# A change to a kernel

A Trainium2 kernel in Tile. Each change is traced through the code before it is run; then its result is given, and at the end why.

## The inputs

From the reference program:

~~~python
D_MODEL = 1024
BATCH = 1
SEQ = 1024
DEPTH = 2
DEC_BATCH = 8
DEC_SEQ = 16
PAST_LEN = 128
CHUNK = 64
N_LAYERS_A = DEPTH // 2
N_LAYERS_B = DEPTH - N_LAYERS_A
HEAD_DIM = 64
N_HEADS = D_MODEL // HEAD_DIM
N_KV_HEADS = 4
GROUP = N_HEADS // N_KV_HEADS
WINDOW_A = 128
LEFT_CHUNKS_A = WINDOW_A // CHUNK
LEFT_CHUNKS_B = 8
WINDOW_B = LEFT_CHUNKS_B * CHUNK
MAX_REL = 128
N_REL = 2 * MAX_REL + 1
D_FF = 4 * D_MODEL
EPS = 1e-6
NEG = -1e30
kernel_name = "yoco_chunk_stream_encoder_step"
_drawn_inputs = setup_inputs
def setup_inputs(seed: int = 0) -> dict:
    key = jax.random.key(seed)
    ks = jax.random.split(key, 24)
    nrm = lambda k, shape, scale: jax.random.normal(k, shape, jnp.float32) * scale
    len_a = min(WINDOW_A, PAST_LEN)
    len_b = min(WINDOW_B, PAST_LEN)
    qkv_w = (N_HEADS + 2 * N_KV_HEADS) * HEAD_DIM
    return {
        "x_prompt": nrm(ks[0], (BATCH, SEQ, D_MODEL), 1.0),
        "x_sample": nrm(ks[1], (DEC_BATCH, DEC_SEQ, D_MODEL), 1.0),
        "cache_k_a": nrm(ks[2], (N_LAYERS_A, DEC_BATCH, len_a, N_KV_HEADS, HEAD_DIM), 1.0),
        "cache_v_a": nrm(ks[3], (N_LAYERS_A, DEC_BATCH, len_a, N_KV_HEADS, HEAD_DIM), 1.0),
        "cache_k_b": nrm(ks[4], (DEC_BATCH, len_b, N_KV_HEADS, HEAD_DIM), 1.0),
        "cache_v_b": nrm(ks[5], (DEC_BATCH, len_b, N_KV_HEADS, HEAD_DIM), 1.0),
        "g_attn": 1.0 + nrm(ks[6], (DEPTH, D_MODEL), 0.05),
        "g_mlp": 1.0 + nrm(ks[7], (DEPTH, D_MODEL), 0.05),
        "w_qkv_a": nrm(ks[8], (N_LAYERS_A, D_MODEL, qkv_w), D_MODEL ** -0.5),
        "g_q_a": 1.0 + nrm(ks[9], (N_LAYERS_A, HEAD_DIM), 0.05),
        "g_k_a": 1.0 + nrm(ks[10], (N_LAYERS_A, HEAD_DIM), 0.05),
        "sink_a": nrm(ks[11], (N_LAYERS_A, N_HEADS), 0.5),
        "w_o_a": nrm(ks[12], (N_LAYERS_A, N_HEADS * HEAD_DIM, D_MODEL), (N_HEADS * HEAD_DIM) ** -0.5),
        "g_kv": 1.0 + nrm(ks[13], (D_MODEL,), 0.05),
        "w_kv": nrm(ks[14], (D_MODEL, 2 * N_KV_HEADS * HEAD_DIM), D_MODEL ** -0.5),
        "g_k_b": 1.0 + nrm(ks[15], (HEAD_DIM,), 0.05),
        "w_q_b": nrm(ks[16], (N_LAYERS_B, D_MODEL, N_HEADS * HEAD_DIM), D_MODEL ** -0.5),
        "g_q_b": 1.0 + nrm(ks[17], (N_LAYERS_B, HEAD_DIM), 0.05),
        "rel_bias_b": nrm(ks[18], (N_LAYERS_B, N_HEADS, N_REL), 0.5),
        "w_o_b": nrm(ks[19], (N_LAYERS_B, N_HEADS * HEAD_DIM, D_MODEL), (N_HEADS * HEAD_DIM) ** -0.5),
        "w_up": nrm(ks[20], (DEPTH, D_MODEL, D_FF), D_MODEL ** -0.5),
        "w_down": nrm(ks[21], (DEPTH, D_FF, D_MODEL), D_FF ** -0.5),
    }
def setup_inputs(seed=0):
    import zlib
    import numpy as np
    out = dict(_drawn_inputs(seed))
    spreads = {}
    factors = {'g_q_a': 4.268, 'g_q_b': 8.0, 'sink_a': 7.199}
    for name, (base, spread) in spreads.items():
        noise = np.random.default_rng([zlib.crc32(name.encode()), seed]).standard_normal(out[name].shape)
        drawn = base * np.exp(spread * noise) if base else spread * noise
        out[name] = __import__('jax').numpy.asarray(drawn.astype(out[name].dtype))
    for name, factor in factors.items():
        out[name] = (out[name] * factor).astype(out[name].dtype)
    return out
~~~

## The kernel

This version passes the check below. Parts that the changes do not touch are left out, as marked.

~~~python
from contextlib import ExitStack, nullcontext
import numpy as np
import concourse.bass as bass
import concourse.tile as tile
from concourse import mybir
F32 = mybir.dt.float32
F32R = mybir.dt.float32r
AF = mybir.ActivationFunctionType
ALU = mybir.AluOpType
AX = mybir.AxisListType
PE = mybir.EngineType.PE
P = 128
D = 1024
KC = D // P
NT = 8
ST = NT
NTILE = NT + 1
H = 16
KV = 4
G = 4
HD = 64
FF = 4096
FB = 256
# ... lines 24 to 29 stand in the diff
NREL = 257
SLOPES = [float(np.float32(2.0) ** np.float32(-8.0 * h / H)) for h in range(1, H + 1)]
C_BA = 0
C_SA = 256
C_SL2 = 544
C_SLS = 560
C_OH = 564
C_W = 568
def shape_constants():
    c = np.zeros((P, C_W), np.float32)
    q = np.arange(P)[:, None]
    k = np.arange(2 * P)[None, :]
    ba = np.abs(q + P - k).astype(np.float32)
    ba[:64, 192:256] = BIG
    ba[64:, 0:64] = BIG
    c[:, C_BA : C_BA + 256] = ba
    sa = np.full((P, 288), BIG, np.float32)
    i = np.arange(16)
    for hh in range(4):
        for b in range(2):
            r = slice(b * 64 + hh * 16, b * 64 + hh * 16 + 16)
            sa[r, b * P : (b + 1) * P] = P + i[:, None] - np.arange(P)[None, :]
            sa[r, 256 + b * 16 : 256 + b * 16 + 16] = np.abs(i[:, None] - i[None, :])
    c[:, C_SA : C_SA + 288] = sa
    s = np.array(SLOPES, np.float32)
    c[:, C_SL2 : C_SL2 + H] = s * s / HD
    c[:, C_SLS : C_SLS + KV] = s.reshape(KV, G).T[np.arange(P) % 64 // 16]
    c[:, C_OH : C_OH + G] = np.arange(P)[:, None] % 64 // 16 == np.arange(G)
    return c
def halves(t):
    return [t[:, 0:4], t[:, 4:8]]
class Build:
    def __init__(self, tc, ins, outs):
        self.tc = tc
        self.nc = tc.nc
        self.ins = ins
        self.outs = outs
    def psum(self, role, shape, name):
        pool, tag = self.roles[role]
        return pool.tile(shape, F32, tag=tag, name=name)
    def psum_pools(self, st, name, banks, roles):
        pools = {}
        for tag, (bufs, _) in banks.items():
            pools[tag] = st.enter_context(
                self.tc.tile_pool(
                    name=f"ps_{name}_{tag}", bufs=bufs, space=bass.MemoryType.PSUM,
                    reuse_waits="tile",
                )
            )
        self.roles = {r: (pools[t], t) for r, t in roles.items()}
    def pool(self, st, name, bufs=1, side=None):
        return st.enter_context(
            self.tc.tile_pool(name=name, bufs=bufs, side=side, reuse_waits="tile")
        )
    def pad(self, st, name, n, side=None):
        self.pool(st, name, side=side).tile([P, n], F32, tag="pad", name="pad")
    def split(self, hi, lo, src, hi_eng="act", lo_eng="dve"):
        nc = self.nc
        if hi_eng == "act":
            a = nc.scalar.copy(hi, src)
        elif hi_eng == "pool":
            a = nc.gpsimd.tensor_copy(hi, src)
        else:
            a = nc.vector.tensor_copy(hi, src)
        e = nc.vector if lo_eng == "dve" else nc.gpsimd
        return a, e.tensor_tensor(lo, src, hi.bitcast(F32), ALU.subtract)
    def raw(self, shape):
        self.nraw += 1
        pool, tag = self.raws[self.nraw % len(self.raws)]
        return pool.tile(shape, F32, tag=tag, name=tag, bufs=2)
    def load_block(self, dst, w, n0, g, ks=range(0, KC, 2), first=False):
        nc = self.nc
        wr = w.rearrange("(k p) n -> p k n", p=P)
        for k0 in ks:
            raw = self.raw([P, 2, 512])
            step = 1 if first else 2
            for k in range(0, 2, step):
                self.gate = nc.sync.dma_start(
                    raw[:, k : k + step], wr[:, k0 + k : k0 + k + step, n0 : n0 + 512]
                )
# ... lines 110 to 158 left out
    def q_stage1(self, work, small, ps, t, nb, fold):
# ... lines 160 to 162 left out
        qr = work.tile([P, 8, HD], F32, tag="qr", name="qr", bufs=self.qrb)
# ... lines 164 to 178 left out
    def q_stage2(self, qpool, qr, t):
        pt = self.transpose_pairs(qr, 4)
        qT = qpool.tile([P, 2, G, P], F32R, tag="qT", name="qT", bufs=2)
# ... lines 182 to 197 left out
    def stack(self, src, even, odd):
        a, b = slice(0, 64), slice(64, 128)
# ... lines 200 to 235 left out
    def k_transpose(self, ks, dst):
        a, b = slice(0, 64), slice(64, 128)
# ... lines 238 to 261 left out
    def load_halves(self, layer, half, t, a, b, e=None):
# ... lines 263 to 269 left out
    def pv_store(self, apool, pv, dst, j):
        nc = self.nc
        t = apool.tile([P, 512], F32, tag="pvt", name="pvt", bufs=2)
# ... lines 273 to 278 left out
    def pv_out(self, apool, pv, oT, j):
        nc = self.nc
        t = apool.tile([64, 2, 2, P], F32, tag="pvt", name="pvt", bufs=1)
# ... lines 282 to 290 left out
    def score_a(self, apool, small, t, j, qT, probs):
# ... lines 292 to 297 left out
        p = apool.tile([P, G, 256], F32, tag="p", name="p", bufs=self.pb)
# ... lines 299 to 335 left out
    def score_b(self, apool, small, t, j, qT, probs):
# ... lines 337 to 350 left out
        for i2 in range(0, G, 2):
# ... lines 352 to 355 left out
            elif far:
                sf = [self.psum("s", [P, 384], "ps_sf") for _ in range(2)]
# ... lines 358 to 376 left out
            for i in range(2):
                h = i2 + i
                p = apool.tile([P, 640], F32, tag="p", name="p", bufs=self.pb)
# ... lines 380 to 388 left out
                ps.append(p)
            h2 = slice(i2, i2 + 2)
# ... lines 391 to 399 left out
    def score_w(self, apool, small, t, j, qT, probs):
# ... lines 401 to 408 left out
        for i2 in range(0, G, 2):
            sl = [self.psum("s", [P, 512], "ps_s")[:, 0:W] for _ in range(2)]
# ... lines 411 to 427 left out
            for i in range(2):
                h = i2 + i
                p = apool.tile([P, 640], F32, tag="p", name="p", bufs=self.pb)
# ... lines 431 to 434 left out
                ps.append(p)
            h2 = slice(i2, i2 + 2)
# ... lines 437 to 448 left out
    def unit(self, up, small, layer, bp, j, v8, gq8, cache_k, cache_v):
# ... lines 450 to 473 left out
        if "p" in self.engs:
            yield
            a, b = slice(0, 64), slice(64, 128)
# ... lines 477 to 512 left out
        for b in range(2):
            r = slice(b * 64, b * 64 + 64)
# ... lines 515 to 527 left out
        for b in range(2):
            c = slice(b * 64, b * 64 + 64)
# ... lines 530 to 561 left out
    def wo_phase(self, layer, sx, x8, wo):
        nc = self.nc
        with ExitStack() as st:
# ... lines 565 to 568 left out
            lo, hi = slice(0, 512), slice(512, 1024)
            def O(t, z):
# ... lines 571 to 575 left out
                else:
                    xs[t] = work.tile([P, D], F32, tag="x", name="x", bufs=3)
# ... lines 578 to 592 left out
            def M(t):
                x = xs[t]
                for n in range(2) if t not in self.wo_done else ():
                    nn = slice(n * 512, n * 512 + 512)
# ... lines 597 to 617 left out
            def T(i, src):
                c = slice(i * P, i * P + P)
                for p in (0, 1, 2, 3, 4, 5, 6):
                    turn(src[p], sx[p], c, slice(0, 4))
# ... lines 622 to 626 left out
                z += t not in self.wo_done
            for n, t in enumerate(order):
                if n + 2 < NTILE:
                    O(order[n + 2], z % 2)
                    z += order[n + 2] not in self.wo_done
                M(t)
                ready.add(t)
                for f in pend:
                    f()
                pend = []
                if t == ST:
                    def sample():
                        for h in range(2):
                            turn(xs[ST][:, h * 512 : h * 512 + 512], x8, slice(0, P), slice(4 * h, 4 * h + 4))
                    pend.append(sample)
                elif (t + 4) % NT in ready:
                    i = t % 4
                    T(i, S(i))
            for f in pend:
                f()
    def combos(self, a11, a12, a21, a22, s):
        tt = self.nc.vector.tensor_tensor
        tt(s[0], a21, a22, ALU.add)
        tt(s[1], s[0], a11, ALU.subtract)
        tt(s[3], a12, s[1], ALU.subtract)
        tt(s[2], a11, a21, ALU.subtract)
    def mm3(self, ps, ah, al, bh, bl, first, last):
        mm = self.nc.tensor.matmul
        a = mm(ps, ah, bh, start=first, stop=False, skip_group_check=True)
        mm(ps, ah, bl, start=False, stop=False, skip_group_check=True)
        return a, mm(ps, al, bh, start=False, stop=last, skip_group_check=True)
    def behind(self, a, b):
        self.tc.add_manual_dep(b.ins, a.ins.name, AFTER, reason="order")
    def follow(self, a, b):
        if self.pe is not None:
            self.behind(self.pe, a)
        self.pe = b
    def up_pools(self, st, layer):
        sx = [None] * 8
        for p in (6, 2, 3, 5, 7, 4, 1, 0):
            pool = self.pool(st, f"h{p}_{layer}", side="right")
            shape = [P, KC, P] if p == 7 else [P, 4, NT // 2 * P]
            sx[p] = [pool.tile(shape, F32R, tag=f"sx{v}", name="sx") for v in range(2)]
        qp = self.pool(st, f"uq{layer}", side="right")
        rp = self.pool(st, f"ur{layer}", side="right")
        return sx[:7], sx[7], (qp, rp)
    def up_raw(self, layer, pools, b):
        rp = pools[1]
        wu = self.ins["w_up"][layer].rearrange("(h k p) n -> h p k n", h=2, p=P)
        raw = []
        for h in range(2):
            r = rp.tile([P, 4, FB], F32, tag="r", name="ru", bufs=3)
            self.nc.sync.dma_start(r, wu[h, :, :, b * FB : (b + 1) * FB])
            raw.append(r)
        return raw
    def up_first(self, layer, pools):
        tt = self.nc.gpsimd.tensor_tensor
        raw = self.up_raw(layer, pools, 0)
        q = [pools[0].tile([P, 4, FB], F32R, tag=f"q{v}", name="wq") for v in range(2)]
        self.split(q[0], q[1], raw[0], "act", "pool")
        both = pools[1].tile([P, 4, FB], F32, tag="r", name="rt", bufs=3)
        b11, b12 = raw[0][:, :, 0:P], raw[0][:, :, P:FB]
        b21, b22 = raw[1][:, :, 0:P], raw[1][:, :, P:FB]
        t = b11, both[:, :, 0:P], b12, both[:, :, P:FB]
        tt(t[0], b12, b11, ALU.subtract)
        tt(t[1], b22, t[0], ALU.subtract)
        tt(t[3], b21, t[1], ALU.subtract)
        tt(t[2], b22, b12, ALU.subtract)
        return raw, q, t
    def mlp_up(self, layer, sx, x8, rp, first):
        nc = self.nc
        tt = nc.vector.tensor_tensor
        with ExitStack() as st:
            self.psum_pools(
                st, f"up{layer}", dict(x=(2, 1), z=(2, 1), y=(2, 1), s=(1, 1), t=(1, 1)),
                dict(x="x", y="y", z="z", s="s", t="t"),
            )
            groups = [[f"t0{n}" for n in (1, 2, 0, 3)] + ["q00", "q01"], ["t11", "t12"], ["t10", "t13"], ["q10", "q11"]]
            home = {}
            for n, tags in enumerate(groups):
# ... lines 707 to 712 stand in the diff
                quad = []
                for h in range(2):
                    if h == 0 and b == 0:
# ... lines 716 to 722 stand in the diff
                    quad.append(q)
                b11, b12 = raw[0][:, :, 0:P], raw[0][:, :, P:FB]
                b21, b22 = raw[1][:, :, 0:P], raw[1][:, :, P:FB]
                t = b11, b22, b12, b21
                if b:
                    tt(t[0], b12, b11, ALU.subtract)
                    tt(t[2], b22, b12, ALU.subtract)
                    tt(t[1], b22, t[0], ALU.subtract)
                    tt(t[3], b21, t[1], ALU.subtract)
                else:
                    t = t0
                ts = [None] * 4
                for n in (1, 2, 0, 3):
                    w = take(f"t{b % 2}{n}")
                    self.split(w[:, 0], w[:, 1], t[n], lo_eng=lo)
                    ts[n] = w[:, 0], w[:, 1]
                q = lambda h, n: [quad[h][v][:, :, n * P : n * P + P] for v in range(2)]
                return quad, [q(0, 0), q(1, 0), q(1, 1), ts[3], ts[0], ts[1], ts[2]]
            def act(t, src):
                a = nc.scalar.activation(t, src, AF.Relu)
                nc.scalar.activation(t, t, AF.Square)
                return a
            def sample(quad):
                s8 = self.psum("s", [P, FB], "ps_s8")
                z = []
                for h in range(2):
                    for k in range(4):
                        kk = h * 4 + k
                        z.append(self.mm3(
                            s8, x8[0][:, kk], x8[1][:, kk], quad[h][0][:, k], quad[h][1][:, k],
                            kk == 0, kk == KC - 1,
                        ))
                self.follow(z[0][0], z[-1][1])
                h8 = hp.tile([P, FB], F32, tag="h8", name="h8")
                self.marks = [act(h8, s8)]
                return h8
            def turn(b, h8):
                t8 = self.psum("t", [P, 2, P], "ps_t8")
                for h in range(2):
                    nc.tensor.transpose(t8[:, h], h8[:, h * P : h * P + P], self.ident)
                h8t = hp.tile([P, 2, 2, P], F32R, tag="h8t", name="h8t")
                self.split(h8t[:, 0], h8t[:, 1], t8)
                nc.gpsimd.dma_start(self.h8d[b], h8t.bitcast(F32))
            def tokens(blk, quad, ws, e, c, with_sample):
                w = c.stop - c.start
                v = [z[:, c] for z in e]
                def product(ps, p, first, last):
                    (wh, wl), (sh, sl) = ws[p], sx[SIDE[p]]
                    z = [
                        self.mm3(
                            ps, wh[:, k], wl[:, k], sh[:, k, c], sl[:, k, c],
                            first and k == 0, last and k == 3,
                        )
                        for k in range(4)
                    ]
                    self.follow(z[0][0], z[-1][1])
                X = self.psum("x", [P, 512], "ps_x")[:, 0:w]
                Y = self.psum("y", [P, 512], "ps_y")[:, 0:w]
                Z = self.psum("z", [P, 512], "ps_z")[:, 0:w]
                product(X, 0, True, True)
                nc.scalar.copy(v[0], X)
                product(Z, 1, True, True)
                tt(v[0], Z, v[0], ALU.add)
                act(v[0], v[0])
                product(X, 5, False, True)
                nc.scalar.copy(v[1], X)
                if with_sample:
                    h8 = sample(quad)
                product(X, 6, False, True)
                a = nc.scalar.copy(v[3], X)
                product(Y, 4, True, True)
                b = tt(v[3], Y, v[3], ALU.add)
                if with_sample:
                    self.marks += [a, b]
                act(v[3], v[3])
                product(X, 3, False, True)
                act(v[2], X)
                if with_sample:
                    turn(blk, h8)
                product(Y, 2, False, True)
                tt(v[1], Y, v[1], ALU.add)
                act(v[1], v[1])
            def wtile(tag):
                return home[tag].tile([P, 4, FB] if tag[0] == "q" else [P, 2, 4, P], F32R, tag=tag, name="w")
# ... lines 807 to 824 stand in the diff
        wd = self.ins["w_down"][layer].rearrange("(b h p) n -> h p b n", h=2, p=P)
        with ExitStack() as st:
            self.psum_pools(st, f"dn{layer}", dict(y=(4, 1), x=(4, 1)), dict(x="x", y="y"))
            kinds = dict(
                s=([P, 2, 4, 512], F32R), w=([P, 2, 4, 512], F32R), h=([P, 4, 2, 2, P], F32R),
                r=([P, 4, 512], F32), p=([P, 4, D], F32),
            )
            homes = {}
            def fresh(tag):
                shape, dt = kinds[tag[0]]
                return homes[tag].tile(shape, dt, tag=tag, name=tag)
            slots = {}
            def place(name, *tags, side=None):
                pool = self.pool(st, f"d{name}{layer}", side=side)
                for t in tags:
                    homes[t] = pool
                    slots[t] = fresh(t)
            def take(tag):
                return slots.pop(tag) if tag in slots else fresh(tag)
            for n, tags in enumerate((("p0",), ("w2",), ("s2",), ("r5", "r6"), ("h8",), ("s1",), ("w1",), ("s0",))):
                place(f"e{n}_", *tags, side="right")
            place("a", "w0", "r1")
            place("b", "r2")
            place("c", "r3")
            place("d", "r4")
            xp = self.pool(st, f"dx{layer}")
            xs = {}
            for t in range(NT // 2, NT):
                xs[t] = xp.tile([P, D], F32, tag=f"x{t}", name="x")
            self.bias_tiles(xp)
            xp.tile([P, 504], F32, tag="pad", name="pad")
            place("g", "r0")
            yp = self.pool(st, f"dy{layer}")
            for t in (ST, 0, 1):
                xs[t] = yp.tile([P, D], F32, tag=f"x{t}", name="x")
            yp = self.pool(st, f"dz{layer}")
            for t in (2, 3):
                xs[t] = yp.tile([P, D], F32, tag=f"x{t}", name="x")
            self.pe = self.sp = None
            self.nr = 0
            def take_raw():
                self.nr += 1
                return take(f"r{RORDER[(self.nr - 1) % 7]}")
            N = [slice(0, 512), slice(512, 1024)]
            ns = NFB // 4
            count = 0
            for s in range(ns):
                b = [[None, None], [None, None]]
                svs = {}
                def load(dst, src):
                    a = nc.sync.dma_start(dst, src)
                    if s == 0:
                        if self.sp is not None:
                            self.behind(self.sp, a)
                        self.sp = a
                def load_b(h, n):
                    r = take_raw()
                    load(r, wd[h, :, s * 4 : s * 4 + 4, N[n]])
                    b[h][n] = r
                def load_s(p):
                    nonlocal count
                    z = take(f"s{count % 3}")
                    svs[p] = z, f"w{(count + (count >= 9) + (count >= 16)) % 3}"
                    count += 1
                    load(z[:, 1].bitcast(F32), self.hd[s][:, p])
                def wsplit(p, src):
                    w = take(svs[p][1])
                    self.cut = self.split(w[:, 0], w[:, 1], src)
                    return w[:, 0], w[:, 1]
                def ssplit(p):
                    z = svs[p][0]
                    self.cut = self.split(z[:, 0], z[:, 1], z[:, 1].bitcast(F32))
                    return z[:, 0], z[:, 1]
                def load_x(*ts):
                    for t in ts if s == 0 else ():
                        load(xs[t], self.xd[t])
                if layer == 0 and s == 1:
                    self.prep_bias(self.dp)
                def load_h():
                    h8 = take("h8")
# ... lines 905 to 924 left out
                def product(banks, w, sv, first, done):
                    for i in range(4):
                        c = slice(i * P, i * P + P)
# ... lines 928 to 951 left out
                X = [bank("x") for _ in range(4)]
# ... lines 953 to 969 left out
                Z = [bank("y") for _ in range(4)]
# ... lines 971 to 984 left out
                Y = [bank("y") for _ in range(4)]
# ... lines 986 to 1017 left out
    def prep_bias(self, dp):
        nc = self.nc
        with ExitStack() as st:
# ... lines 1021 to 1031 left out
            def fsrc(h, off, n, nh, hs, w):
                return bass.AP(
                    tensor=ra.tensor, offset=ra.offset + h * P * 384 + 127 + off,
                    ap=[[383, n], [hs * P * 384, nh], [1, w]],
# ... lines 1036 to 1038 left out
            for h4 in range(G):
                for b in range(2):
                    r = slice(b * 64 + h4 * 16, b * 64 + h4 * 16 + 16)
# ... lines 1042 to 1046 left out
    def load_gains(self, pool):
        nc, I = self.nc, self.ins
        g = pool.tile([5 * KC, P], F32, tag="pvt", name="g", bufs=1)
# ... lines 1050 to 1068 left out
    def run(self):
        nc, tc = self.nc, self.tc
        I = self.ins
# ... lines 1072 to 1078 left out
        with ExitStack() as top:
            cp = self.pool(top, "const")
            self.pad(top, "edge", 104, "right")
            dp = top.enter_context(tc.tile_pool(name="dram", bufs=1, space=bass.MemoryType.DRAM))
# ... lines 1083 to 1099 left out
            self.oTd = [
                [
                    [dram([P, 2 if t < NT and CFG[l]["o2"] else 1, 4, P], f"oTd{l}_{b}_{t}")
# ... lines 1103 to 1109 left out
            self.hd = [dram([P, 7, 4, 512], f"hd{n}") for n in range(NFB // 4)]
            self.h8d = [dram([P, 2, 2, P], f"h8d{n}") for n in range(NFB)]
            self.qT8d = [[dram([P, 512], f"qT8d{l}_{j}") for j in range(KV)] for l in range(2)]
# ... lines 1113 to 1122 left out
            for layer in range(2):
                with ExitStack() as st:
# ... lines 1125 to 1135 left out
                    with ExitStack() as more:
                        self.wa.append(self.pool(more, f"wb{layer}"))
                        wo = self.attention(layer)
                    sx, x8, rp = self.up_pools(st, layer)
                    first = self.up_first(layer, rp)
                    self.wo_phase(layer, sx, x8, wo)
                    low.close()
                    self.mlp_up(layer, sx, x8, rp, first)
                self.mlp_down(layer, y if layer else lambda t: self.xd[t])
    def sinks(self, ring):
        nc, I = self.nc, self.ins
# ... lines 1147 to 1161 left out
    def attention(self, layer):
        nc, I = self.nc, self.ins
# ... lines 1164 to 1179 left out
        with ExitStack() as st:
# ... lines 1181 to 1192 left out
            self.scratch = lambda s, d, n: work.tile(s, d, tag="scr", name=n, bufs=2)
# ... lines 1194 to 1206 left out
            def X(t):
                if A and t == ST:
                    xr[t] = apool.tile([P, D], F32, tag="qT", name="x", bufs=2)
                elif A:
                    xr[t] = work.tile([P, D], F32, tag="x", name="x", bufs=2)
                elif t == ST:
                    nb = cfg["bias_bufs"]
                    x = ring.tile([P, G, 256], F32, tag="biasB", name="x", bufs=nb)
# ... lines 1215 to 1218 left out
            def N(t, at="h"):
# ... lines 1220 to 1224 left out
                elif at == "p" and A:
                    hh = apool.tile([P, 2, 4, P], F32R, tag="p", name="hh", bufs=cfg["p_bufs"])
                    hl = apool.tile([P, 2, 4, P], F32R, tag="p", name="hl", bufs=cfg["p_bufs"])
                    hh, hl = ([z[:, 0], z[:, 1]] for z in (hh, hl))
                elif at == "pt":
                    hh = [apool.tile([P, 4, P], F32R, tag="pth", name="hh") for _ in range(2)]
                    hl = [apool.tile([P, 4, P], F32R, tag="ptl", name="hl") for _ in range(2)]
                else:
                    n = cfg["p_bufs"]
                    hh = [apool.tile([P, 4, P], F32R, tag="p", name="hh", bufs=n) for _ in range(2)]
                    hl = [apool.tile([P, 4, P], F32R, tag="p", name="hl", bufs=n) for _ in range(2)]
# ... lines 1236 to 1241 left out
            def spill(t):
                for z in range(2):
                    c = slice(4 * z, 4 * z + 4)
# ... lines 1245 to 1255 left out
            def chunks(t, w, done, role):
                ps = []
                def chunk(k):
                    if k == 0:
                        ps.append(self.psum(role, [P, 512], "ps_mm"))
# ... lines 1261 to 1277 left out
            def Q1(t, nb, role="m"):
                def done(ps):
                    qss[t] = self.q_stage1(work, small, ps, t, nb, A)
                return chunks(t, lambda: wq[nb], done, role)
# ... lines 1282 to 1317 left out
            def V(g, fills=()):
# ... lines 1319 to 1327 left out
                for i, (get, *r) in enumerate(l):
                    if not cfg["sf"]:
                        pend.append((self.p_split(apool, get), *r))
                    for _ in range(-(-ns * i // n), -(-ns * (i + 1) // n)):
                        next(scores, None)
                    if cfg["sf"]:
                        pend.append((self.p_split(apool, get), *r))
# ... lines 1335 to 1350 left out
            def WO(t, half):
# ... lines 1352 to 1357 left out
                elif kind == 1:
                    oh = work.tile([P, 4, P], F32R, tag="qr", name="oh", bufs=self.qrb)
                    ol = work.tile([P, 4, P], F32R, tag="qr", name="ol", bufs=self.qrb)
# ... lines 1361 to 1365 left out
                if home == "x":
                    xt = work.tile([P, D], F32, tag="x", name="xo", bufs=2)
# ... lines 1368 to 1375 left out
                def chunk(i):
# ... lines 1377 to 1380 left out
                    nn = slice(n * 512, n * 512 + 512)
# ... lines 1382 to 1387 left out
            def bias_b(j):
                b = ring.tile([P, G, 256], F32, tag="biasB", name="biasB", bufs=cfg["bias_bufs"])
# ... lines 1390 to 1396 left out
            wq = {}
# ... lines 1398 to 1437 left out
            if 1 not in psp:
                wq[0] = self.wslot()
                self.load_block(wq[0], wq_src, 0, gq)
# ... lines 1441 to 1457 left out
            if 1 in psp:
                wq[0] = self.wslot()
                for k0 in range(0, KC, 2):
                    self.load_split(wq[0], 1, [k0, k0 + 1])
# ... lines 1462 to 1479 left out
            for _ in range(cfg["la"] - 2):
# ... lines 1481 to 1509 left out
            def load(n, i):
                if n == 0:
                    if i == 0:
                        wq[1] = self.wslot()
                    if 2 not in psp:
                        self.load_block(wq[1], wq_src, 512, gq, [2 * i])
                    else:
                        self.load_split(wq[1], 2, [2 * i, 2 * i + 1])
# ... lines 1518 to 1565 left out
            for _ in u_prev:
# ... lines 1567 to 1631 left out
def kernel(**inputs):
# ... lines 1633 to 1645 left out
    for i, (shape, dtype) in enumerate(_OUTS):
        dt = mybir.dt.from_np(np.dtype(dtype))
        outs.append(nc.dram_tensor(f"out_{i}", shape, dt, kind="ExternalOutput").ap())
# ... lines 1649 to 1652 left out
~~~

## The check

Each version is built for the chip and then run in the instruction-level simulator with its race detector on. The run must end, and the outputs must be finite and agree with the reference within bounds. A version can fail by a data race, a semaphore race, a deadlock, NaN or inf, wrong values, a read of memory that it has not written, or a refusal by the build. The simulator fills memory that was never written with NaN and refuses most reads of bytes that still belong to an earlier tile. Tile gives a tile its slot at its first write; tiles of one tag take their slots in the order in which the code first writes them, while other ready work may be reordered; a deadlock over slots is found when the kernel is built.

## Change 1, to the kernel above

~~~diff
--- before.py
+++ after.py
@@ -24,6 +24,7 @@
 NFB = FF // FB
 SIDE = (0, 1, 6, 2, 3, 4, 5)
 HB = 11
+EARLY_BLOCKS = 2
 RORDER = (0, 1, 5, 2, 3, 6, 4)
 EPS = 1e-6
 BIG = 1e30
@@ -707,6 +708,7 @@
                 wp = self.pool(st, f"uw{n}_{layer}")
                 home.update((t, wp) for t in tags)
             hp = self.pool(st, f"uh{layer}")
+            qe = self.pool(st, f"ue{layer}", side="right")
             def weights(b):
                 raw, q0, t0 = first if b == 0 else (self.up_raw(layer, rp, b), None, None)
                 lo = "dve" if b else "pool"
@@ -716,7 +718,7 @@
                         quad.append(q0)
                         continue
                     q = [
-                        take(f"q{b % 2}{v}") if h else rp[0].tile([P, 4, FB], F32R, tag=f"q{v}", name="wq")
+                        take(f"q{b % 2}{v}") if h else (qe if b == 1 else rp[0]).tile([P, 4, FB], F32R, tag=f"q{v}", name="wq")
                         for v in range(2)
                     ]
                     self.split(q[0], q[1], raw[h], lo_eng=lo)
@@ -807,18 +809,28 @@
             new = {t: wtile(t) for tags in groups for t in tags}
             take = lambda tag: new.pop(tag) if tag in new else wtile(tag)
             self.pe = None
-            for b in range(NFB):
-                quad, ws = weights(b)
-                e = [hp.tile([P, 512], F32, tag="h", name="hc", bufs=HB) for _ in range(4)]
-                if b == 0:
-                    tokens(b, quad, ws, e, slice(0, 256), False)
-                    tokens(b, quad, ws, e, slice(256, 512), True)
-                else:
-                    tokens(b, quad, ws, e, slice(0, 512), True)
-                s = [hp.tile([P, 512], F32, tag="h", name="hs", bufs=HB) for _ in range(3)]
+            halves = [slice(0, 256), slice(256, 512)]
+            def htile(name):
+                return hp.tile([P, 512], F32, tag="h", name=name, bufs=HB)
+            def finish(b, e):
+                s = [htile("hs") for _ in range(3)]
                 self.combos(*e, [s[0], s[1], e[2], s[2]])
                 for p, z in enumerate((e[0], e[1], e[3], s[0], s[1], e[2], s[2])):
                     nc.gpsimd.dma_start(self.hd[b // 4][:, p, b % 4], z)
+            begun = []
+            for b in range(EARLY_BLOCKS):
+                quad, ws = weights(b)
+                e = [htile("hc") for _ in range(4)]
+                tokens(b, quad, ws, e, halves[0], False)
+                begun.append((b, quad, ws, e))
+            for b, quad, ws, e in begun:
+                tokens(b, quad, ws, e, halves[1], True)
+                finish(b, e)
+            for b in range(EARLY_BLOCKS, NFB):
+                quad, ws = weights(b)
+                e = [htile("hc") for _ in range(4)]
+                tokens(b, quad, ws, e, slice(0, 512), True)
+                finish(b, e)
     def mlp_down(self, layer, out):
         nc = self.nc
         tt = nc.vector.tensor_tensor
~~~

### Trace

1. Hunks in order.
- `EARLY_BLOCKS = 2`: a new module constant.
- `qe = self.pool(st, f"ue{layer}", side="right")`: a new right-side SBUF pool with bufs=1.
- In `weights`, h=0 of block 1 takes tags `q0`/`q1` from `qe` instead of `rp[0]`, as [P,4,256] F32R.
- The block loop is rewritten. Blocks 0 and 1 run tokens 0:256, then blocks 0 and 1 run tokens 256:512 plus `finish`, then blocks 2..15 run whole. Tags touched: `h` (11 slots), the raw tag `r`, the `q`/`t` weight tags, `h8` and `h8t`, PSUM tags x, y, z, s, t, and DRAM `hd` and `h8d`.

2. Names. `halves` becomes a local list in `mlp_up`. A module function `halves(t)` exists, so does `mlp_up` call it? The printed body (`weights`, `act`, `sample`, `turn`, `tokens`, `wtile`) contains no such call, and the nested functions use only `c`. `qe` is assigned before `weights` is first called. `finish` and `htile` are defined before use, and `begun` keeps each block's `quad, ws, e`.

3. Who writes the `qe` tiles before they are read? For b=1, h=0, `q` is two `qe` tiles, and `self.split(q[0], q[1], raw[h], lo_eng=lo)` writes both in full. They are read through `quad[0]`, by `q(0, 0)` in `tokens` and by `sample`. ACT writes `hi` and VectorE writes `lo`, both in SBUF from SBUF; operands are as before and only the address differs.

4. Is the second pool needed? Block 0's h=0 pair comes from `up_first` in `pools[0]` and lives until `tokens(0, ..., halves[1], True)` has run `sample(quad)`. Had block 1 used `rp[0]` at bufs=1, its first write would wait for reads ordered behind `tokens(1, halves[0])` in the PE chain, which is a cycle. `qe` removes that wait.

5. The remaining weight tags. Block 0 takes `q00,q01,t00..t03`; block 1 takes `q10,q11,t10..t13`, because the tags use `b % 2`. All twelve differ, so both blocks' weights can be live together. Block 2 returns to `q0v`, `t0n` and `rp[0]`'s `q0/q1`; it is traced after both `halves[1]` calls, so its waits point only at block 0 reads already earlier in the PE chain. Block 3's h=0 uses `rp[0]`, after block 2. No cycle forms.

6. Raw tiles: tag `r`, bufs=3. `up_first` fills three: `ru`, `ru`, `rt`. Block 1's two `ru` take the slots of block 0's raws. Are those held until block 0's second half? Their readers are the splits in `up_first` and `weights(0)` and the subtracts; `tokens` reads only `quad` and `ws`. They free without any matmul. Block 2 takes the `rt` slot and one of block 1's, freed likewise by splits.

7. Tag `h`, HB=11. Block 0's `hc`: 4 tiles, block 1's `hc`: 4, giving 8 live. `finish(0)` takes 3 `hs`, giving 11, exactly full. `finish(1)` needs 3 more; first-write order gives it slots of block 0's e tiles, which free after the subtracts of `combos` and the `hd` DMAs of `finish(0)`. Those depend on nothing in `finish(1)`. Block 2's four `hc` take the remaining block 0 slots in turn. A middle trip, b=7, holds 4+3 plus the following block's 4 = 11. At b=15 only the old releases remain. The first early block to ask for a twelfth slot therefore asks after its releaser was traced.

8. Are half-filled e tiles read early? `tokens(.., halves[0], ..)` writes columns 0:256 of v[0], v[1], v[3] and v[2]. `combos` and the DMAs read all 512, and they stand in `finish`, after `tokens(.., halves[1], True)` wrote 256:512. Both halves of blocks 0 and 1 are written, and no unwritten bytes are read.

9. PE ordering. `follow` adds an edge from `self.pe` to each product's first matmul, and `self.pe` advances in trace order: (0, half 0), (1, half 0), (0, half 1), (1, half 1), block 2. These edges follow program order, as do the data edges. Does `wo_phase` wait on any of these? It is traced earlier, so the second half of `sx` is produced independently of `tokens(1, halves[0])`.

10. PSUM. The banks are x 2, y 2, z 2, s 1, t 1, together 8, unchanged. Each `tokens` call takes its own X, Y and Z and drains them before it ends. X accumulates through products 0, 5, 6 and 3 inside one call, with `start` only at product 0; the Trainium skill's PSUM page says a `first_mm` clears bits over the whole bank, and each of these tiles owns a bank. Interleaving blocks therefore cannot clear another open group. For blocks 0 and 1, `s8` and `t8` appear only in the `halves[1]` calls, once per block.

11. `sample` and `turn` run once per block with that block's `quad` and `blk`: block 0, then block 1. `h8`, `h8t` at bufs=1 serialize as before. `self.hd[b // 4][:, p, b % 4]` and `self.h8d[b]` receive the right b, through `finish`'s argument and `tokens(b, ...)`. `self.marks` ends with block 15's instructions, as before.

12. Space. `qe` is 2×4×256×4 = 8192 B. Up phase, right: edge 416; `sx` 7×16384; p==7 8192; uq 8192; ur 12288; total 143776. Left: `uw` 49152; `uh` 22528+1024+2048 = 25600. The sum is 218528, and 226720 with `qe`, plus the const pool, against 229376 active bytes. The passing sum already exceeds 208 KiB, so the scratch reserved here is evidently smaller; its size is not printed.

13. A comparison with `mlp_down` is tighter. Right: 16+16+16+16+8+16+16+16 = 120 KiB + 416. Left: a to d 48 KiB; dx 16384 + bias tiles + 2016; `r0` 8192; dy+dz 20 KiB. That is 219520 + bias tiles + const, and it fits. The new up phase needs the same provided dx is at least 25600, that is bias tiles of 7200 B, or provided slack exists. `bias_tiles` is left out. The layouts mirror one another: a to d match `uw0..uw3`, dy and dz match ur and uq, the e-pools match `sx`, so `r0` appears to sit in an 8192 B gap between `uh` and `ur`. That suggests a fit but does not prove one.

14. Stack order and reuse. `qe` opens on the right above ur and closes with `mlp_up`'s own stack before `up_pools`' stack closes, so the order is last in, first out. If `r0` later covers `qe`'s bytes, `reuse_waits="tile"` makes it wait for block 1's reads, which come long before the down phase.

15. Weighing. Slots, order and values close on printed lines; the riskiest new access is block 1's h=0 weight pair living beside block 0's, closed by `(qe if b == 1 else rp[0])`. The remaining doubt is the 8192 B of SBUF, where a build refusal would come first. The forecast is a pass.

Verdict before the run: it passes the check (chance of passing: 82 in 100).

### Result

The version passed the check.

## Why change 1 passed

A near version deadlocked:

~~~text
DeadlockException: Deadlock detected!
Tile r0_9571 (needed by I-9572, InstDMACopy from kernel.py::886) is waiting for a slot of tag 'r0' (without tag= or offset=, a tile's tag is its name) of pool 'dg0' (bufs=1); all of that tag's slots are held by r0_9025.
Tile wq_5964 (needed by I-5966, InstTensorCopy from kernel.py::90) is waiting for a slot of tag 'q0' of pool 'uq0' (bufs=1); all of that tag's slots are held by wq_5257.
Tile ru_6389 (needed by I-6390, InstDMACopy from kernel.py::680) is waiting for a slot of tag 'r' of pool 'ur0' (bufs=3); all of that tag's slots are held by ru_5960, ru_5962, ru_6387.
[cut]
~~~

From that version to this one:

~~~diff
--- before.py
+++ after.py
@@ -709,4 +709,5 @@
                 home.update((t, wp) for t in tags)
             hp = self.pool(st, f"uh{layer}")
+            qe = self.pool(st, f"ue{layer}", side="right")
             def weights(b):
                 raw, q0, t0 = first if b == 0 else (self.up_raw(layer, rp, b), None, None)
@@ -718,5 +719,5 @@
                         continue
                     q = [
-                        take(f"q{b % 2}{v}") if h else rp[0].tile([P, 4, FB], F32R, tag=f"q{v}", name="wq")
+                        take(f"q{b % 2}{v}") if h else (qe if b == 1 else rp[0]).tile([P, 4, FB], F32R, tag=f"q{v}", name="wq")
                         for v in range(2)
                     ]
~~~

The easiest place to break is the first weight pair of block 1. Block 0's pair comes from `up_first`, in pool `uq`, tags `q0`/`q1`, one slot each. It is still read by `sample(quad)` and product 0 inside `tokens(b, quad, ws, e, halves[1], True)`. That call now follows `tokens(1, ..., halves[0], False)`, and `follow` places its matmuls behind that call's on the PE.

Without `qe`, block 1's first write of `q0` needs block 0's last read. That read is ordered behind matmuls that need block 1's pair: a cycle. The rule comes from the code (`behind`, one slot) and the message.

The near version lacks just `qe` and `(qe if b == 1 else rp[0])`. Its message names it: `wq_5964` waits for `q0` of `uq0`, `bufs=1`, held by `wq_5257`, likely block 1 and block 0. The `ru_6389` wait on `ru_5960`, `ru_5962`, `ru_6387` is likely downstream, since unsplit raw tiles stay held; so too `r0_9571`.

The other tags close. `b % 2` gives twelve distinct `q`/`t` weight tags. `h` reaches 4+4+3 = 11 = `HB`, and later requests wait only on work earlier in the chain. Both column halves are written before `finish` reads them.

On a chip. No chip run of this version is shown, and a pass in the simulator leaves that open.

The trace in hindsight. The forecast was right. Step 4 decided it: it predicted the cycle that `qe` removes, before the near version's message showed it; steps 5 to 7 and 9 close the other slots. The recounts hold: 143776 B on the right, 218528 B before and 226720 B with `qe`, and 219520 B plus bias tiles and const in the down phase. Steps 12 and 13 left the fit open, resting on the unprinted const pool and `bias_tiles`; the pass settles that this layout builds, though not the size of either.

To carry over. When a loop is reordered so that two blocks' weights are live together, list each tag with one slot and ask whether its last reader now stands, in the forced engine order, behind work that needs the next tile of that tag.
